# A change to a kernel

A Trainium2 kernel in raw Bass. Each change is traced through the code before it is run; then its result is given, and at the end why.

## The inputs

From the reference program:

~~~python
D_MODEL = 1024
BATCH = 1
SEQ = 512
DEPTH = 2
HEAD_DIM = 64
N_HEADS_A = 8
N_HEADS_B = 8
N_KV_HEADS_B = 2
DILATED_BRANCHES = ((128, 1), (512, 4), (2048, 16))
WINDOW_B = 128
REL_BUCKETS = 32
REL_MAX_DIST = 1024
N_REL_HEADS = N_HEADS_A + N_HEADS_B
D_ATTN_IN = (3 * N_HEADS_A + N_HEADS_B + 2 * N_KV_HEADS_B) * HEAD_DIM
D_ATTN_OUT = (N_HEADS_A + N_HEADS_B) * HEAD_DIM
RWKV_HEAD = 64
RWKV_HEADS = D_MODEL // RWKV_HEAD
DECAY_LORA = 64
AAA_LORA = 64
GATE_LORA = 128
D_FF = 4 * D_MODEL
N_ATTN_LAYERS = (DEPTH + 1) // 2
N_RWKV_LAYERS = DEPTH // 2
NORM_EPS = 1e-6
GN_EPS = 64e-5
NEG_INF = -1e30
F32 = jnp.float32
DEPTH_2 = 1
PLE_DIM = 256
S5_WIDTH = 512
S5_GROUP = 16
S5_GROUPS = S5_WIDTH // S5_GROUP
S5_STATE = 64
S5_DT_MIN = 1e-3
S5_DT_MAX = 1e-1
LRU_WIDTH = 1280
LRU_HEADS = 10
LRU_HEAD_DIM = LRU_WIDTH // LRU_HEADS
LRU_C = 8.0
CONV_WIDTH = 4
IN_COLS = 2 * S5_WIDTH + 2 * LRU_WIDTH + 2 * D_MODEL
_drawn_inputs = setup_inputs
def setup_inputs(seed=0):
    out = dict(first_inputs(seed))
    for name, value in second_inputs(seed + 1).items():
        if name != "x":
            out[name + "_2"] = value
    return out
def setup_inputs(seed=0):
    import zlib
    import numpy as np
    out = dict(_drawn_inputs(seed))
    spreads = {}
    factors = {'attn_sink': 8.0,
     'rk_gn_b': 4.613,
     'rk_w1': 5.709,
     'rk_w2': 6.013,
     's5_a_re_2': 64.0,
     's5_a_im_2': 37.576,
     's5_log_dt_2': 45.056,
     's5_b_re_2': 52.864,
     's5_b_im_2': 54.632,
     's5_c_re_2': 52.768,
     's5_c_im_2': 51.952,
     'conv_b_2': 5.697,
     'lru_b_a_2': 44.761,
     'lru_b_x_2': 8.0,
     'g_post_2': 2.849}
    for name, (base, spread) in spreads.items():
        noise = np.random.default_rng([zlib.crc32(name.encode()), seed]).standard_normal(out[name].shape)
        drawn = base * np.exp(spread * noise) if base else spread * noise
        out[name] = __import__('jax').numpy.asarray(drawn.astype(out[name].dtype))
    for name, factor in factors.items():
        out[name] = (out[name] * factor).astype(out[name].dtype)
    return out
~~~

## The kernel

This version passes the check below. Parts that the changes do not touch are left out, as marked.

~~~python
# ... lines 1 to 4 stand in the diff
P = 128
SEQ = 512
D = 1024
DT = D // P
FF = 4 * D
FT = FF // P
HEAD = 64
NORM_EPS = 1e-6
GN_EPS = 64e-5
# ... lines 14 to 35 left out
SINK_W = 3 * P + SEQ
SINK_AT = 4
PAD = SEQ + 2
LPAD = SEQ + CONV - 1
F32 = mybir.dt.float32
# ... lines 41 to 44 left out
DENSE = [
    ("qk", 13, DT), ("v", 5, DT), ("attn_out", DT, DT),
    ("up0a", FT // 2, DT), ("down0a", DT, FT // 2), ("up0b", FT // 2, DT), ("down0b", DT, FT // 2),
    ("r", DT, DT), ("lora_w", 1, DT), ("k", DT, DT), ("lora_a", 1, DT), ("lora_g", 2, DT), ("rv", DT, DT), ("o", DT, DT),
# ... lines 49 to 55 stand in the diff
    first_block, first_tile, last_tile, split_count, lead_count = {}, {}, [], [], {}
    tile = split = 0
    for name, n, k in DENSE:
        first_block[name], first_tile[name] = len(last_tile), tile
        units = n * k
        for b in range(-(-units // UPB)):
# ... lines 62 to 65 left out
            split += name in SPLIT
# ... lines 67 to 69 left out
FIRST_BLOCK, FIRST_TILE, LAST_TILE, SPLIT_COUNT, LEAD_COUNT = plan()
SHAPE = {name: (n, k) for name, n, k in DENSE}
NBLOCKS = len(LAST_TILE)
IN_TILES = ([("s5x", x) for x in range(XT)] + [("lrux", x) for x in range(LT)] + [("gs", x) for x in range(DT)]
            + [("gl", x) for x in range(DT)] + [("s5g", x) for x in range(XT)] + [("lrug", x) for x in range(LT)])
IN_COLUMN = {"s5x": 0, "s5g": XT, "lrux": 2 * XT, "lrug": 2 * XT + LT, "gs": 2 * XT + 2 * LT, "gl": 2 * XT + 2 * LT + DT}
FOLDED = (2, 6)
# ... lines 77 to 82 stand in the diff
LOW_BY_VECTOR = []
# ... lines 84 to 89 stand in the diff
    return sum(1 if f in FOLDED else 6 if f in JOINED else 0 if f - 1 in JOINED else 2 if f % 2 else DT for f in range(n))
def crossed_sum(x):
    return 4 * x - 2 if x else 1
def added_sums(x):
# ... lines 94 to 117 left out
for _name, _n in [("eps", 4), ("mean", 4), ("ident", P), ("head_sum", P), ("center", CH), ("iota", SEQ), ("carry", SEQ),
# ... lines 119 to 123 left out
def constants():
    c = np.zeros((P, NCONST), np.float32)
    def put(name, a):
        c[:, CONSTS[name]:CONSTS[name] + a.shape[1]] = a
    heads = np.kron(np.eye(P // HEAD), np.ones((HEAD, HEAD)))
    put("mean", np.full((P, 4), 1.0 / D))
    put("head_sum", heads)
    put("ident", np.eye(P))
    put("iota", np.broadcast_to(np.arange(SEQ, dtype=np.float32), (P, SEQ)))
    put("carry", np.broadcast_to(np.arange(SEQ) % CH != 0, (P, SEQ)))
    row, col = np.arange(CH)[:, None], np.arange(CH)[None, :]
    def both(m):
        return np.concatenate([m, m], axis=0)
    def level(rows_first, l):
        w = 1 << l
        same = (row // (2 * w)) == (col // (2 * w))
        low, high = (row, col) if rows_first else (col, row)
        return same & (low // w % 2 == 0) & (high // w % 2 == 1)
    put("eye", both(np.eye(CH)))
    put("center", both(np.eye(HEAD) - 1.0 / HEAD))
# ... lines 144 to 150 stand in the diff
    n = np.abs(d)
    nf = np.maximum(n, 1).astype(np.float32)
    large = 8 + (np.log(nf / np.float32(8)) / np.float32(np.log(1024 / 8)) * np.float32(8)).astype(np.int32)
    bucket = np.where(d > 0, 16, 0) + np.where(n < 8, n, np.minimum(large, 15))
    onehot = np.zeros((32, 2 * SEQ), np.float32)
# ... lines 156 to 158 left out
    line_a = np.where(count > 0, np.log(np.maximum(count, 1)), NEG)
    line_b = np.where(n <= 128, 0.0, NEG)
    lines = np.concatenate([np.broadcast_to(line_a, (8, 2 * SEQ)), np.broadcast_to(line_b, (8, 2 * SEQ))])
    return onehot, lines.astype(np.float32)
def program(nc, t, out):
    ctx = ExitStack()
    with ctx:
# ... lines 166 to 168 left out
        def sem(name):
            if name not in sems:
                sems[name] = ctx.enter_context(nc.semaphore(name))
            return sems[name]
        def rounded(name, buf, width, first=0, dtype=F32R):
            return nc.alloc_sbuf_tensor_at(name, [P, width], dtype, offset=nc.lookup_mloc(buf).addr + 4 * first)
        ring = sb("ring", RING * BLOCK)
# ... lines 176 to 200 left out
        def take_parts(name, width):
            value, low = take(width), rounded(name + "_lo", arena, width, top[0] - width)
            return value, low, take_rounded(name + "_hi", width)
        def bank(b, width=SEQ):
            return ps[:, b * SEQ:b * SEQ + width]
        def out_bank(name, j):
            return bank(j if LEAD <= j < LED.get(name, 0) else (FIRST_TILE[name] + j) % 2)
        def tile(buf, i):
            return buf[:, bass.ts(i, SEQ)]
# ... lines 210 to 215 left out
        def const(name, i=0, width=P):
            return consts[:, CONSTS[name] + i * width:CONSTS[name] + (i + 1) * width]
# ... lines 218 to 249 left out
        def derived(at, n=1):
# ... lines 251 to 257 left out
        bias = [take(SINK_W) for _ in range(4)]
# ... lines 259 to 280 left out
        k_mix_hi = rounded("k_mix_hi", arena, DT * SEQ, top[0])
        y_hi = rounded("y_hi", arena, DT * SEQ, top[0])
        kk = take(DT * SEQ)
        kTr = take(DT * SEQ)
        r_mix_hi = rounded("r_mix_hi", arena, DT * SEQ, top[0])
# ... lines 286 to 288 left out
        lora2 = take(6 * P)
        pair0 = top[0]
        r_mix_lo = rounded("r_mix_lo", arena, DT * SEQ, top[0])
# ... lines 292 to 305 stand in the diff
        o_sb, dev = beside[2:4], beside[4:6]
        joined = [arena[:, pair0 + (8 + 2 * d) * SEQ:pair0 + (10 + 2 * d) * SEQ].rearrange("p (n s) -> p n s", n=2)
                  for d in range(2)]
        for d in range(2):
            R[d]["Ma"], R[d]["alT"] = over_mixes[8 + 2 * d], over_mixes[9 + 2 * d]
            R[d]["M0"], R[d]["M1"] = [over_mixes[14:16], beside[0:2]][d]
            R[d]["Q"], R[d]["step"], R[d]["S"] = R[d]["Ma"], R[d]["alT"], R[d]["T"]
# ... lines 313 to 373 left out
        y_ready, y_taken = sem("y_ready"), sem("y_taken")
# ... lines 375 to 377 left out
        def _(sp):
            def slot_free(b):
                if b in LEAD_COUNT:
                    sp.wait_ge(sem("lead_used"), LEAD_COUNT[b])
                else:
                    sp.wait_ge(y_ready, LAST_TILE[b])
            def stream(first, end):
                b = first
                while b < end:
                    step, m = None, 1
                    while b >= RING and b + RING * (m + 1) <= end:
# ... lines 389 to 395 left out
                        step, m = min(gaps), m + 1
                    if m >= 2:
                        with sp.Fori(0, m) as i:
                            for j in range(RING):
                                sp.wait_ge(y_ready, i * step + LAST_TILE[b + j - RING])
# ... lines 401 to 422 left out
            def load_bias(i, half):
                for e in range(2):
                    head = i * 2 + e if half == 0 else i + 8 + 4 * e
                    src = bass.AP(lines_dram, head * (2 * SEQ), [[1, P], [1, SINK_W]])
                    sp.dma_start(bias[2 * half + e], src).then_inc(sem(f"bias_landed_{2 * half + e}"), 16)
# ... lines 428 to 440 left out
            sp.wait_ge(y_ready, FIRST_TILE["r"])
# ... lines 442 to 451 left out
            sp.wait_ge(y_ready, t0)
# ... lines 453 to 475 left out
        def _(pe):
            def dense(name, rhs, steps=1, rhs_ready=None, after=None, lead=None, midway=None):
# ... lines 478 to 481 left out
                def product(i, j, x):
# ... lines 483 to 494 left out
                    if name in SPLIT:
                        high, low = rhs(x)
# ... lines 497 to 507 left out
                def step(i):
                    first = 0
                    if lead is not None:
                        first = wide or LEAD
                        for x in range(k):
                            lead(x)
                            for j in range(first):
# ... lines 515 to 517 left out
                                if x == k - 1:
                                    mm.then_inc(y_ready, 1)
                                elif wide and (x * wide + j) % UPB == UPB - 1:
                                    mm.then_inc(sem("lead_used"), 1)
                    for j in range(first, per):
# ... lines 523 to 527 left out
                        mm.then_inc(y_ready, 1)
# ... lines 529 to 605 left out
            dense("qk", lambda x: (tile(attn_u_hi, x), u_lo_tile(x)), lead=split_tile(0))
# ... lines 607 to 641 left out
            pe.wait_ge(y_taken, FIRST_TILE["qk"] + DT + 1)
            scores(0)
            t0, b0 = FIRST_TILE["v"], FIRST_BLOCK["qk"]
            for j in range(5):
# ... lines 646 to 649 left out
                for tok in range(4):
                    for x in range(DT):
                        at = (b % RING) * BLOCK + x * P
                        y = bank((t0 + j) % 2)[:, tok * P:(tok + 1) * P]
                        high = attn_u_hi[:, x * SEQ + tok * P:x * SEQ + (tok + 1) * P]
                        low = u_lo[:, x * PAD + 1 + tok * P:x * PAD + 1 + (tok + 1) * P]
# ... lines 656 to 659 left out
                mm.then_inc(y_ready, 1)
            pe.wait_ge(y_taken, FIRST_TILE["attn_out"])
# ... lines 662 to 671 left out
            dense("attn_out", lambda x: (tile(attnT_hi, x), tile(attnT_lo, x)),
                  rhs_ready=lambda j, x: pe.wait_ge(sem("attn_split"), 2 * (x % 4) + x // 4 + 1) if j == 0 else None,
                  midway=summed_squares(1))
# ... lines 675 to 691 left out
            def head_norm(x):
                pe.wait_ge(sem("kk_squared"), x + 1)
                if x >= 2:
                    pe.wait_ge(sem("kk_clamped"), x - 1)
                nc.tensor.matmul(bank(4 + x % 2), const("head_sum"), sq[:, x % 2 * SEQ:(x % 2 + 1) * SEQ],
                                 start=True, stop=True).then_inc(sem("kk_summed"), 1)
            def hidden_product(n, step, d, b):
                k = 2 * step + d
                rows = slice(d * HEAD, (d + 1) * HEAD) if step < 2 else slice(0, P)
# ... lines 701 to 703 left out
            def first_hidden(step):
                if step == 0:
                    pe.wait_ge(sem("lora2_landed"), 16)
                else:
                    pe.wait_ge(sem("z_taken"), 2 * step)
                for d in range(2):
                    hidden_product(first, step, d, 3)
            first, last = (lambda per, c=0: c), (lambda per, c=0: (DT - 1) * per + c)
            def beside_values(j, x):
                at = j * DT + x
# ... lines 714 to 720 stand in the diff
                    pe.wait_ge(sem("mixed"), DT * m + x + 1)
# ... lines 722 to 736 stand in the diff
            pe.wait_ge(sem("kk_ready"), DT)
            def each(out, a, b):
                for c in range(NCH):
# ... lines 740 to 743 left out
            def each_turned(out, a, by="eye"):
                for c in range(NCH):
                    for e in range(2):
                        rows, at = slice(e * HEAD, (e + 1) * HEAD), slice(c * CH, (c + 1) * CH)
                        mm = nc.tensor.matmul(out[rows, at], a[rows, at], const(by, 0, CH)[rows, :],
                                              start=True, stop=True)
                return mm
            def each_scored(d, F):
                for c in range(NCH):
                    for e in range(2):
                        rows, crossed, at = slice(e * HEAD, (e + 1) * HEAD), slice((1 - e) * HEAD, (2 - e) * HEAD), slice(c * CH, (c + 1) * CH)
                        chain = nc.tensor.matmul(B[d][crossed, at], F["al"][rows, at], F["be"][rows, at], start=True, stop=True)
                        if c == NCH - 1 and e == 1:
                            chain.then_inc(sem("scores_ready"), 1)
                        direct = nc.tensor.matmul(C[d][rows, at], F["ka"][rows, at], F["al"][rows, at], start=True, stop=True)
# ... lines 759 to 767 left out
                        mm = nc.tensor.matmul(A[d][crossed, at], F["al"][rows, at], const("eye", 0, CH)[rows, :], start=True, stop=True)
# ... lines 769 to 801 left out
            def pair(parity, n, prev, nxt):
                F = feats[parity]
# ... lines 804 to 825 left out
                for l in range(1, LEVELS):
# ... lines 827 to 839 left out
                    for d in range(2):
# ... lines 841 to 857 left out
                        if l == 3:
# ... lines 859 to 866 left out
                            each_stacked([C[d], O[d]], F[d], F[d]["ro"]).then_inc(sem("scores_ready"), 1)
# ... lines 868 to 882 left out
                            mm = nc.tensor.matmul(B[d][e * HEAD:(e + 1) * HEAD, at], F[d][("ka", "be")[e]][:, at], v_u[d][e][:, at],
                                                  start=j == 0, stop=True, skip_group_check=True)
# ... lines 885 to 895 left out
                        mm = nc.tensor.matmul(O[d][rows, at], R[d]["S"][rows, at], F[d]["ro"][rows, at],
                                              start=False, stop=True, skip_group_check=True)
# ... lines 898 to 948 left out
                            mm = nc.tensor.matmul(B[d][rows, at], R[d]["step"][rows, at], R[d]["S"][rows, at],
                                                  start=False, stop=True, skip_group_check=True)
# ... lines 951 to 974 left out
            def s5_in(p):
# ... lines 976 to 979 left out
                pe.wait_ge(y_taken, FIRST_TILE["w_in"] + max(p // 2 + 1, LED["w_in"]))
# ... lines 981 to 1006 left out
            dense("w_in", lambda x: (tile(in_u_hi, x), u_lo_tile(x)), lead=split_tile(3), after=s5_slot)
            t0, b0 = FIRST_TILE["lru"], FIRST_BLOCK["lru"]
            for n in range(2 * LT):
# ... lines 1010 to 1015 left out
                nc.tensor.matmul(bank((t0 + n) % 2), ring[:, at:at + P], conv[n // 2], start=True, stop=True
                                 ).then_inc(y_ready, 1)
# ... lines 1018 to 1032 left out
        def _(act):
# ... lines 1034 to 1037 left out
            def split_high(b, i=0, step=0):
                slot = slice(b % RING * BLOCK, (b % RING + 1) * BLOCK)
                act.wait_ge(landed[b % RING], i * (16 * step // RING) + 16 * (b // RING + 1))
                nc.scalar.activation(ring_hi[:, slot], ring[:, slot], ACT.Copy).then_inc(sem("weights_high"), 1)
# ... lines 1042 to 1050 left out
            def root_mean(n):
# ... lines 1052 to 1054 left out
                nc.scalar.activation(root(n), bank(7)[:, 0:BLOCKS], ACT.Sqrt, bias=const("eps", 0, 1)).then_inc(sem("rms_ready"), 1)
            def joined_root(n):
                act.wait_ge(sem("sq_summed"), sums_before(n))
                nc.scalar.activation(root(n), joined_square, ACT.Sqrt).then_inc(sem("rms_ready"), 1)
            def pre_norm(n):
                for x in range(DT):
# ... lines 1061 to 1064 left out
                    if n in FOLDED:
                        g = col("norm_g", n * DT + x)
                        nc.scalar.activation(tile(mlp_u_hi, x), tile(h, x), ACT.Copy, scale=g).then_inc(sem("u_high"), 1)
# ... lines 1068 to 1070 left out
            def take_out(name, n, dst=wbuf, splits=0, splits_next=False):
                for x in range(DT):
# ... lines 1073 to 1076 left out
                    act.wait_ge(y_ready, FIRST_TILE[name] + x + 1)
# ... lines 1078 to 1082 left out
            def take_tile(name, x, dst, func=ACT.Copy, **kw):
                act.wait_ge(y_ready, FIRST_TILE[name] + x + 1)
# ... lines 1085 to 1099 left out
            nc.scalar.activation(derived(MAG, ST), derived(X_, ST), ACT.Exp).then_inc(sem("s5_exp"), 1)
            nc.scalar.activation(tmp(0), derived(X_, ST), ACT.Tanh, scale=0.5).then_inc(sem("s5_exp"), 1)
            act.wait_ge(sem("lam_abs"), 1)
            nc.scalar.activation(tmp(10)[:, 0:LT], tmp(9)[:, 0:LT], ACT.Exp, scale=-1.0).then_inc(sem("s5_exp"), 1)
            nc.scalar.activation(tmp(1), derived(TH_, ST), ACT.Sin).then_inc(sem("s5_exp"), 1)
            nc.scalar.activation(tmp(2), derived(TH_, ST), ACT.Sin, scale=0.5).then_inc(sem("s5_exp"), 1)
            for x in range(DT):
# ... lines 1107 to 1111 left out
                act.wait_ge(y_ready, FIRST_TILE["qk"] + x + 1)
                nc.scalar.activation(by_block(tile(qT, x))[:, :, ::-1], by_block(bank((FIRST_TILE["qk"] + x) % 2)), ACT.Copy,
                                     scale=float(HEAD) ** -0.5).then_inc(y_taken, 1)
            for x in range(5):
                split_high(DT + x + AHEAD)
                take_tile("qk", DT + x, tile(kT, x))
# ... lines 1118 to 1154 left out
            def turn_table(j):
# ... lines 1156 to 1160 left out
                nc.scalar.activation(c, a, ACT.Sin, scale=TWO_PI / 2).then_inc(sem("table_step"), 1)
                nc.scalar.activation(sn, a, ACT.Sin, scale=TWO_PI).then_inc(sem("table_step"), 1)
# ... lines 1163 to 1165 left out
                nc.scalar.activation(c, c, ACT.Copy, scale=-2.0, bias=1.0).then_inc(sem("table_step"), 1)
                act.wait_ge(sem("table_step"), 4 * j + 4)
                act.dma_start(tables_dram[j], cs).then_inc(sem(f"table_stored_{j % 2}"), 16)
            def mlp(n, first_norm):
# ... lines 1170 to 1172 left out
                def positive(j, i=0):
                    name = f"up{n}{'ab'[j // (FT // 2)]}"
                    t0 = FIRST_TILE[name] + j % (FT // 2)
                    act.wait_ge(y_ready, i * 8 + (t0 + 1))
# ... lines 1177 to 1182 left out
                for half, part in enumerate("ab"):
# ... lines 1184 to 1200 left out
                    for x in range(DT):
                        for b in range(b0 + 2 * x + AHEAD, b0 + 2 * x + 2 + AHEAD):
                            split_high(b)
                        if half == 0:
                            if n == 1 and x:
                                turn_table(2 * x - 1 if x < DT - 1 else 2 * x - 2)
                            act.wait_ge(y_ready, t0 + x + 1)
# ... lines 1208 to 1210 left out
                        else:
# ... lines 1212 to 1214 left out
                            nc.scalar.activation(joined_tile(2, x), tile(wbuf, x), ACT.Square, scale=g).then_inc(sem("sq_ready"), 1)
# ... lines 1216 to 1225 left out
            def mix_start(m, x):
                if m == 0:
                    act.wait_ge(sem("normed"), normed_before(3) + 2 * x + 2)
                if x == 0 and m in (3, 4):
                    act.wait_ge(y_ready, FIRST_TILE["r"] + DT)
                if x == 0 and m == 5:
                    act.wait_ge(y_ready, FIRST_TILE["k"] + DT)
# ... lines 1233 to 1235 left out
            def mix_high(m, x):
                act.wait_ge(sem("mixed"), m * DT + x + 1)
                nc.scalar.activation(tile(mix_parts[m][0], x), tile(mixes[m], x), ACT.Copy).then_inc(sem("mix_high"), 1)
            def mix_starts(m):
                for x in range(DT):
                    mix_start(m, x)
                    if m == 0:
                        mix_high(m, x)
                        if x >= 4:
                            split_high(FIRST_BLOCK["r"] + x)
            def take_split(name, dst, after, beside=None, early=0):
                b0 = FIRST_BLOCK[name]
                wide = LED[name]
                for b in range(b0 + RING + early, b0 + wide + AHEAD):
                    split_high(b)
                for x in range(DT):
                    if wide <= x < DT - AHEAD:
                        split_high(b0 + x + AHEAD)
                    if after is not None and x >= DT - AHEAD:
                        split_high(FIRST_BLOCK[after] + x + AHEAD - DT)
# ... lines 1256 to 1258 left out
            def k_mix_beside(x):
# ... lines 1260 to 1262 left out
                if x == DT - 1:
                    for y in range(3):
                        mix_high(2, y)
            def lora_mixes_beside(x):
                for y in (2 * x, 2 * x + 1):
                    mix_start(3 + y // DT, y % DT)
            def kk_square(x):
                if x >= 2:
# ... lines 1271 to 1279 stand in the diff
                if step == 0:
                    nc.scalar.activation(F[d]["ka"], z, ACT.Sigmoid, bias=pair_col("w0", n, d)
                                         ).then_inc(sem("z_taken"), 1)
                elif step == 1:
                    nc.scalar.activation(F[d]["be"], z, ACT.Sigmoid, bias=pair_col("a0", n, d)
# ... lines 1285 to 1287 left out
            def features(n, F, step, b=3):
                for d in range(2):
                    feature(n, F, step, d, b)
            def decays(n, F, d):
                act.wait_ge(sem("decay_scanned"), n(2, d + 1))
                nc.scalar.activation(F[d]["ka"], F[d]["ro"], ACT.Exp, scale=DECAY).then_inc(sem("decays_ready"), 1)
# ... lines 1294 to 1299 stand in the diff
            mix_starts(1)
            take_split("r", rT, "k", k_mix_beside, LED["r"] + AHEAD - RING)
            split_high(FIRST_BLOCK["k"] + AHEAD)
            mix_high(2, 3)
            take_tile("lora_w", 0, lo_w, ACT.Tanh)
            mix_high(2, 4)
            split_high(FIRST_BLOCK["k"] + AHEAD + 1)
            for x in range(5, DT):
# ... lines 1308 to 1345 stand in the diff
            def out_logs(n):
                for d in range(2):
                    act.wait_ge(sem("var_ready"), n(2, d + 1))
                    nc.scalar.activation(dev[d], bank(4 * d + 3), ACT.Ln, scale=1.0 / HEAD, bias=const("eps", 1, 1)
                                         ).then_inc(sem("deviation"), 1)
            def out_inverses(n):
                for d in range(2):
                    act.wait_ge(sem("deviation"), n(2, d + 1))
                    nc.scalar.activation(dev[d], dev[d], ACT.Exp, scale=-0.5).then_inc(sem("deviation_inverse"), 1)
# ... lines 1355 to 1361 left out
            def pair(parity, n, prev, nxt):
                F, G = feats[parity], feats[1 - parity]
# ... lines 1364 to 1403 left out
                for j in range(NCH - 1):
                    for d in range(2):
# ... lines 1406 to 1410 left out
                        nc.scalar.activation(R[d]["S"][:, to * CH:(to + 1) * CH], bank(4 * d + 1)[:, c * CH:(c + 1) * CH], ACT.Identity,
                                             scale=p_end[parity][d][:, c:c + 1]).then_inc(sem("state_ready"), 1)
# ... lines 1413 to 1437 left out
            for n, (name, x) in enumerate(IN_TILES):
# ... lines 1439 to 1443 left out
                act.wait_ge(y_ready, t0 + n + 1)
# ... lines 1445 to 1465 left out
            for x in range(LT):
                act.wait_ge(y_ready, t0 + 2 * x + 1)
                nc.scalar.activation(rate[x], bank((t0 + 2 * x) % 2), ACT.Sigmoid, bias=col("b_a", x)).then_inc(y_taken, 1)
                act.wait_ge(y_ready, t0 + 2 * x + 2)
                if x >= 2:
                    act.wait_ge(sem("lru_in"), x - 1)
                nc.scalar.activation(i_t[x % 2], bank((t0 + 2 * x + 1) % 2), ACT.Sigmoid, bias=col("b_x", x)).then_inc(y_taken, 1)
            def decay_rates(first, end):
                for x in range(first, end):
                    act.wait_ge(y_taken, t0 + 2 * x + 1)
                    nc.scalar.activation(lru_a[x], rate[x], ACT.Exp, scale=der[:, SP8 + x:SP8 + x + 1]).then_inc(sem("a_ready"), 1)
                    act.wait_ge(sem("a_ready"), x + 1)
                    nc.scalar.activation(rate[x], rate[x], ACT.Tanh, scale=der[:, SP4 + x:SP4 + x + 1]).then_inc(sem("tanh_ready"), 1)
            def glu_gate(x):
                at = FIRST_TILE["glu"] + 2 * x
                act.wait_ge(y_ready, at + 1)
                if x >= 1:
                    act.wait_ge(y_taken, at)
                nc.scalar.activation(sgt[x % 2], bank(at % 2), ACT.Tanh, scale=0.5).then_inc(y_taken, 1)
# ... lines 1485 to 1490 left out
            for x in range(LT):
                act.wait_ge(sem("tanh_ready"), x + 1)
                nc.scalar.activation(rate[x], rate[x], ACT.Sqrt).then_inc(sem("root_ready"), 1)
            glu_gate(3)
            act.wait_ge(y_ready, FIRST_TILE["w_bl"])
# ... lines 1496 to 1520 left out
            for x in range(DT):
                act.wait_ge(y_ready, FIRST_TILE["gate"] + x + 1)
# ... lines 1523 to 1532 left out
        def _(dve):
            V_ = nc.vector
# ... lines 1535 to 1541 left out
            def inverse_root(n):
# ... lines 1543 to 1545 left out
                V_.reciprocal(root_inverse(n), root(n)).then_inc(sem("root_inverted"), 1)
# ... lines 1547 to 1568 left out
            def crossed(n, x):
                dve.wait_ge(y_taken, FIRST_TILE["down0b" if n == 3 else "down1b"] + x + 1)
# ... lines 1571 to 1580 left out
            def joined_inverses(n):
# ... lines 1582 to 1589 left out
                V_.tensor_scalar(s, s, NORM_EPS, None, ALU.max).then_inc(sem("sq_summed"), 1)
# ... lines 1591 to 1594 left out
            def branch_added(n, x, normed):
                dve.wait_ge(sem("normed"), normed_before(n) + normed)
                V_.tensor_tensor(tile(h, x), tile(h, x), tile(wbuf, x), ALU.add).then_inc(sem("h_ready"), 1)
# ... lines 1598 to 1602 left out
            def split_low(name, x):
                b = FIRST_BLOCK[name] + x
                slot = slice(b % RING * BLOCK, (b % RING + 1) * BLOCK)
                dve.wait_ge(sem("weights_high"), SPLIT_COUNT[b])
                dve.wait_ge(sem("weights_split"), SPLIT_COUNT[b] - 1)
                V_.tensor_tensor(ring_lo[:, slot], ring[:, slot], ring_hi[:, slot].bitcast(F32), ALU.subtract
                                 ).then_inc(sem("weights_split"), 1)
# ... lines 1610 to 1629 left out
            TT, TS, STT = V_.tensor_tensor, V_.tensor_scalar, V_.scalar_tensor_tensor
# ... lines 1631 to 1638 left out
            TS(th, th, PI_BELOW, -PI_BELOW, ALU.min, ALU.max).then_inc(sem("s5_angles"), 1)
# ... lines 1640 to 1704 left out
            TS(mu0, mu0, -1.0, 1.0, ALU.mult, ALU.add).then_inc(sem("mu_ready"), 1)
            link(TS(der[:, OMKA:OMKA + DT], cs("k_a", DT), -1.0, 1.0, ALU.mult, ALU.add))
            link(TS(small[:, 24:32], cols[:, COLS["sink"] + 8:COLS["sink"] + 16], -1.0, None, ALU.mult))
            V_.tensor_copy(small[:, 40:41], der[:, OMKA:OMKA + 1]).then_inc(sem("s5c_ready"), 1)
# ... lines 1709 to 1723 left out
            def weights(n):
                r, at = n % 4, slice(SINK_AT, SINK_AT + key_width(n))
                dve.wait_ge(sem("p_ready"), n + 1)
                V_.reciprocal(small[:, 16 + r:17 + r], small[:, 8 + r:9 + r]).then_inc(sem("rden_ready"), 1)
                dve.wait_ge(sem("rden_ready"), n + 1)
                TS(p_sb[r][:, at], p_sb[r][:, at], small[:, 16 + r:17 + r], None, ALU.mult).then_inc(sem("p_scaled"), 1)
# ... lines 1730 to 1755 left out
            def mlp(n, first_norm):
# ... lines 1757 to 1768 left out
                for half, part in enumerate("ab"):
                    if half == 0:
# ... lines 1771 to 1776 left out
                        TS(root(first_norm), bank(7)[:, 0:BLOCKS], NORM_EPS, None, ALU.add).then_inc(sem("rms_ready"), 1)
# ... lines 1778 to 1793 left out
                for x in range(DT):
                    if x >= 2:
                        joined_added(first_norm + 1, x - 1)
                    dve.wait_ge(y_ready, t0 + x + 1)
# ... lines 1798 to 1804 left out
            def mix_low(m, x):
                dve.wait_ge(sem("mix_high"), DT * (m // 2) + x + 1)
                high, low = mix_parts[m]
                TT(tile(low, x), tile(mixes[m], x), tile(high, x).bitcast(F32), ALU.subtract).then_inc(sem("mix_split"), 1)
# ... lines 1809 to 1816 left out
            for y in range(DT + 2):
# ... lines 1818 to 1829 left out
                if y in (3, 4):
                    split_low("r", y - 1)
                if y in (7, 8):
                    split_low("r", y - 3)
            split_low("r", 6)
# ... lines 1835 to 1860 stand in the diff
            dve.wait_ge(sem("kk_ready"), DT)
            def ends(a, d):
                return chunks(a)[:, :, CH - 1] if d == 0 else chunks(a)[:, :, 0]
            def decay_sums(n, F, d):
                r = F[d]
                dve.wait_ge(sem("z_taken"), n(6, 1 + d))
                src, dst = (r["ka"], r["ro"]) if d == 0 else (r["ka"][:, ::-1], r["ro"][:, ::-1])
                V_.tensor_tensor_scan(dst, const("carry", 0, SEQ), src, 0.0, ALU.mult, ALU.add
                                      ).then_inc(sem("decay_scanned"), 1)
            def kd_factor(n, F, d):
                dve.wait_ge(sem("z_taken"), n(6, 3 + d))
                TS(F[d]["kd"], F[d]["be"], pair_col("k_a", n), der[:, bass.ds(n(1, OMKA), 1)], ALU.mult, ALU.add
                   ).then_inc(sem("kd_factor"), 1)
            def decayed_kk(n, F, ends_at, d):
                r = F[d]
                to, at, first = [(slice(1, CH), slice(0, CH - 1), 0), (slice(0, CH - 1), slice(1, CH), CH - 1)][d]
                al, by = chunks(r["al"]), chunks(pair_tile(kk, n))
                dve.wait_ge(sem("decays_ready"), n(4, 2 * (d + 1)))
                V_.tensor_copy(ends_at[d], ends(r["ro"], d)).then_inc(sem("p_end_ready"), 1)
                STT(out=al[:, :, to], in0=chunks(r["ro"])[:, :, at], scalar=-1.0, in1=by[:, :, to],
                    op0=ALU.mult, op1=ALU.mult)
                TS(al[:, :, first], by[:, :, first], -1.0, None, ALU.mult).then_inc(sem("al_ready"), 1)
            def decayed_r(n, F, d):
                dve.wait_ge(sem("p_end_ready"), n(2, d + 1))
                dve.wait_ge(sem("al_ready"), n(2, d + 1))
                TT(F[d]["ro"], F[d]["ro"], pair_tile(rT, n), ALU.mult).then_inc(sem("features_v"), 1)
# ... lines 1887 to 1889 left out
                STT(out=r["kd"], in0=r["kd"], scalar=pair_col("r_k", n), in1=pair_tile(rT, n), op0=ALU.mult,
                    op1=ALU.mult).then_inc(sem("bonus_terms"), 1)
# ... lines 1892 to 1895 left out
            def out_bonus(n, F, d):
                dve.wait_ge(sem("bonus_ready"), n(2, d + 1))
                TT(F[d]["al"], pair_tile(vTr, n), bank(4 * d + 2), ALU.mult).then_inc(sem("bonus_done"), 1)
# ... lines 1899 to 1917 left out
            def pair(parity, n, prev, nxt):
                F, G = feats[parity], feats[1 - parity]
                for d in range(2):
                    dve.wait_ge(sem("l_copied"), n(2, d + 1))
                    dve.wait_ge(sem("tt_filled"), n(2, d + 1))
# ... lines 1923 to 1925 left out
                    V_.transpose(R[d]["T"], R[d]["TT"]).then_inc(sem("t_started"), 1)
# ... lines 1927 to 1933 left out
                for l in range(1, LEVELS):
                    for d in range(2):
# ... lines 1936 to 1939 left out
                        V_.copy_predicated(old, own.bitcast(mybir.dt.int32), new).then_inc(sem("t_updated"), 1)
                        if l < LEVELS - 1:
                            dve.wait_ge(sem("t_updated"), n(10, k + 1))
                            V_.transpose(R[d]["TT"], R[d]["T"]).then_inc(sem("t_turned"), 1)
# ... lines 1944 to 1966 left out
                V_.tensor_copy(chunks(R[1]["Q"]), parts(1)[:, :, 1, :]).then_inc(sem("inner_added"), 1)
                for e in range(2):
                    ins = V_.tensor_copy(of_head(chunks(v_u[1][e]), 1 - e), of_head(parts(1), 1 - e)[:, :, 0, :])
                ins.then_inc(sem("inner_added"), 1)
                eye = const("eye", 0, CH).unsqueeze(1).to_broadcast([P, NCH - 2, CH])
                for d in range(2):
                    dve.wait_ge(sem("inner_ready"), n(8, 5 + d))
                    TT(chunks(R[d]["step"])[:, 1:NCH - 1], chunks(bank(4 * d + 2))[:, 1:NCH - 1], eye, ALU.add
                       ).then_inc(sem("inner_added"), 1)
                for d in range(2):
                    dve.wait_ge(sem("inner_ready"), n(8, 7 + d))
                    used = slice(1, NCH) if d == 0 else slice(0, NCH - 1)
                    ro = chunks(F[d]["ro"])[:, used]
                    TT(ro, ro, chunks(bank(4 * d))[:, used], ALU.add).then_inc(sem("inner_added"), 1)
# ... lines 1981 to 1987 left out
                    decayed_kk(nxt, G, p_end[1 - parity], 1)
                    decayed_r(nxt, G, 1)
                out_bonus(n, F, 1)
# ... lines 1991 to 1996 stand in the diff
                kd_factor(first, feats[0], d)
            for d in range(2):
                decayed_kk(first, feats[0], p_end[0], d)
# ... lines 2000 to 2087 left out
            def glu_pair(x):
# ... lines 2089 to 2093 left out
                dve.wait_ge(y_ready, t0 + 2 * x + 2)
# ... lines 2095 to 2111 left out
            for x in range(DT):
                recurrence(x + 2)
                dve.wait_ge(y_ready, t0 + x + 1)
# ... lines 2115 to 2119 left out
            for x in range(DT):
                dve.wait_ge(y_ready, t0 + x + 1)
# ... lines 2122 to 2149 left out
        def _(pool):
# ... lines 2151 to 2154 left out
            def split_low(b, i=0, step=0):
                slot = slice(b % RING * BLOCK, (b % RING + 1) * BLOCK)
                if b - 1 in LOW_BY_VECTOR:
                    assert step == 0
                    pool.wait_ge(sem("weights_split"), SPLIT_COUNT[b] - 1)
                pool.wait_ge(sem("weights_high"), i * step + SPLIT_COUNT[b])
                G.tensor_tensor(ring_lo[:, slot], ring[:, slot], ring_hi[:, slot].bitcast(F32), ALU.subtract
                                ).then_inc(sem("weights_split"), 1)
            def split_stream(first, end):
                assert (end - first) % RING == 0
                with pool.Fori(0, (end - first) // RING) as i:
                    for j in range(RING):
                        split_low(first + j, i, RING)
            for b in range(FIRST_BLOCK["attn_out"] + AHEAD):
                split_low(b)
# ... lines 2170 to 2172 left out
                    pool.wait_ge(sem("p_ready"), 16 * i)
                for r in range(4):
                    head = i + 4 * (r % 2)
                    G.tensor_copy(s_sb[r][:, SINK_AT - 1:SINK_AT], small[:, 24 + head:25 + head]).then_inc(sem("sink_placed"), 1)
# ... lines 2177 to 2183 stand in the diff
            def features(n, F, d):
                r = F[d]
                pool.wait_ge(sem("kd_factor"), n(2, d + 1))
                G.tensor_tensor(r["kd"], r["kd"], pair_tile(kTr, n), ALU.mult).then_inc(sem("kd_ready"), 1)
                G.tensor_tensor(r["be"], r["be"], pair_tile(kk, n), ALU.mult).then_inc(sem("rate_kk"), 1)
                pool.wait_ge(sem("decays_ready"), n(4, 2 * (d + 1)))
                pool.wait_ge(sem("rate_kk"), n(2, d + 1))
                G.tensor_tensor(r["be"], r["be"], r["ka"], ALU.mult).then_inc(sem("be_ready"), 1)
                pool.wait_ge(sem("be_ready"), n(2, d + 1))
                pool.wait_ge(sem("kd_ready"), n(2, d + 1))
                G.tensor_tensor(r["ka"], r["ka"], r["kd"], ALU.mult).then_inc(sem("features_p"), 1)
            def units(d):
                eye = const("eye", 0, CH).unsqueeze(1).to_broadcast([P, NCH, CH])
# ... lines 2197 to 2206 left out
                        units(d)
                    features(nxt, feats[1 - parity], 1)
            first = lambda per, c=0: c
            pool.wait_ge(sem("kk_ready"), DT)
            features(first, feats[0], 0)
            features(first, feats[0], 1)
            for d in range(2):
                units(d)
            over_pairs(pair)
            split_stream(FIRST_BLOCK["o"], FIRST_BLOCK["w_in"])
            b0 = FIRST_BLOCK["w_in"]
            split_low(b0)
            split_low(b0 + 1)
            pool.wait_ge(y_ready, FIRST_TILE["w_in"])
            G.memset(lrux.rearrange("p (t n) -> p t n", t=LT)[:, :, 0:CONV - 1], 0.0).then_inc(sem("conv_zeroed"), 1)
            for b in range(b0 + 4, b0 + 8):
                split_low(b)
# ... lines 2224 to 2227 left out
            for x in range(DT):
# ... lines 2229 to 2233 left out
                if x >= 5 and x < DT - 1:
                    split_low(FIRST_BLOCK["w_out"] + x - 5)
            for x in range(2, DT + 2):
                split_low(FIRST_BLOCK["w_out"] + x)
            b0 = FIRST_BLOCK["gate"]
            for x in range(2, DT):
                split_low(b0 + x)
# ... lines 2241 to 2250 left out
def lay_out(**inputs):
# ... lines 2252 to 2256 left out
    qk = np.concatenate([wi[:, 0:na], wi[:, 3 * na:4 * na][:, order], wi[:, na:2 * na], wi[:, 4 * na:4 * na + P]], axis=1)
# ... lines 2258 to 2263 left out
    w_in = units(a["w_in_2"][0])
# ... lines 2265 to 2272 left out
        for part, at in (("a", slice(0, half)), ("b", slice(half, FF))):
# ... lines 2274 to 2322 left out
~~~

## The check

Each version is built for the chip and then run in the instruction-level simulator with its race detector on. The run must end, and the outputs must be finite and agree with the reference within bounds. A version can fail by a data race, a semaphore race, a deadlock, NaN or inf, wrong values, a read of memory that it has not written, or a refusal by the build. The simulator fills memory that was never written with NaN and refuses most reads of bytes that still belong to an earlier tile.

## Change 1, to the kernel above

~~~diff
--- before.py
+++ after.py
@@ -1,4 +1,5 @@
 from contextlib import ExitStack
+import math
 import numpy as np
 import concourse.bass as bass
 from concourse import mybir
@@ -49,7 +50,7 @@
     ("up1a", FT // 2, DT), ("down1a", DT, FT // 2), ("up1b", FT // 2, DT), ("down1b", DT, FT // 2),
     ("w_in", 2 * XT + 2 * LT + 2 * DT, DT), ("lru", 2 * LT, 1), ("glu", 2 * XT, XT), ("w_bs", DT, XT), ("w_bl", DT, LT), ("w_out", DT, DT), ("ple", DT, PLE // P), ("gate", DT, DT),
 ]
-SPLIT = {"qk", "v", "attn_out", "r", "k", "o", "w_in", "up0a", "down0a", "up0b", "down0b", "up1a", "down1a", "up1b", "down1b",
+SPLIT = {"qk", "v", "attn_out", "r", "k", "rv", "o", "w_in", "up0a", "down0a", "up0b", "down0b", "up1a", "down1a", "up1b", "down1b",
          "w_out", "ple", "gate"}
 LED = {"up0a": 3, "r": 6, "k": 3, "up1a": 3, "w_in": 4}
 def plan():
@@ -77,6 +78,8 @@
 JOINED = (3, 7)
 MIXES = [("r", 0), ("lora_w", 1), ("k", 2), ("lora_a", 4), ("lora_g", 5), ("rv", 3)]
 NORM_STEPS = 6
+HIDDEN_AT = (31, 34, 50)
+KK_SHIFT = 16
 LATE_TABLES = 3
 LEAD = 2
 WIDE = 3
@@ -84,6 +87,7 @@
 LOW_BY_VECTOR += [FIRST_BLOCK["gate"] + b for b in range(2)]
 LOW_BY_VECTOR += [FIRST_BLOCK["r"] + b for b in range(2, DT)] + [FIRST_BLOCK["k"] + b for b in range(4)]
 LOW_BY_VECTOR += [FIRST_BLOCK["w_in"] + b for b in range(2, 4)]
+LOW_BY_VECTOR += [FIRST_BLOCK["rv"]]
 def normed_before(n):
     return DT * (n - sum(f < n for f in FOLDED))
 def means_before(n):
@@ -144,7 +148,7 @@
     put("incl", np.concatenate([both(row <= col), both(row >= col)], axis=1))
     put("strict", np.concatenate([both(row < col), both(row > col)], axis=1))
     put("level", np.concatenate([both(level(d == 1, l)) for d in range(2) for l in range(LEVELS)], axis=1))
-    put("eps", np.broadcast_to(np.array([NORM_EPS, GN_EPS, 0.0, 1.0], np.float32), (P, 4)))
+    put("eps", np.broadcast_to(np.array([NORM_EPS, GN_EPS, 0.5 * KK_SHIFT * math.log(2.0), 1.0], np.float32), (P, 4)))
     return c
 def bias_constants():
     d = np.arange(2 * SEQ) - (SEQ - 1)
@@ -292,14 +296,15 @@
         k_mix_lo = rounded("k_mix_lo", arena, DT * SEQ, top[0] + DT * SEQ)
         mix_r, mix_k = [take(DT * SEQ) for _ in range(2)]
         mixes = [mix_r, kTr, mix_k, mix_r, vTr, mix_k]
-        mix_parts = {0: (r_mix_hi, r_mix_lo), 2: (k_mix_hi, k_mix_lo)}
+        v_mix_hi, v_mix_lo = r_mix_lo, k_mix_lo
+        mix_parts = {0: (r_mix_hi, r_mix_lo), 2: (k_mix_hi, k_mix_lo), 5: (v_mix_hi, v_mix_lo)}
         top[0] = pair0
         ring_hi_values = rounded("ring_hi_values", ring_hi, RING * BLOCK, dtype=F32)
         of_u, of_ring, of_ring_hi = [[b[:, n * SEQ:(n + 1) * SEQ] for n in range(RING * BLOCK // SEQ)]
                                      for b in (u, ring, ring_hi_values)]
         over_mixes = [take(SEQ) for _ in range(2 * DT)]
         beside = [take(SEQ) for _ in range((ARENA - top[0]) // SEQ - 1)] + [spare[:, :]]
-        FEATURES = ["al", "ro", "ka", "be", "kd", "g"]
+        FEATURES = ["ka", "be", "ro", "kd", "al", "g"]
         homes = [of_u + of_ring_hi[4:], of_ring_hi[0:4] + over_mixes[0:8]]
         feats = [[{name: home[6 * d + n] for n, name in enumerate(FEATURES)} for d in range(2)] for home in homes]
         R = [{"T": over_mixes[12 + d], "L": of_ring[4 + d], "X": of_ring[6 + d], "TT": of_ring[d]} for d in range(2)]
@@ -714,7 +719,7 @@
                 if at % NORM_STEPS == 0 and at < DT * NORM_STEPS:
                     head_norm(at // NORM_STEPS)
                 for step in range(3):
-                    if at == DT * NORM_STEPS + 5 * step:
+                    if at == HIDDEN_AT[step]:
                         first_hidden(step)
             for m, (name, _) in enumerate(MIXES):
                 def mix_ready(x):
@@ -722,15 +727,20 @@
                 def mix_once(j, x):
                     if j == 0:
                         mix_ready(x)
-                    if name == "rv":
-                        beside_values(j, x)
                 def parts_ready(x):
                     pe.wait_ge(sem("mix_split"), DT * (m // 2) + x + 1)
+                def value_parts(j, x):
+                    if j == 0:
+                        parts_ready(x)
+                    beside_values(j, x)
                 if name in ("r", "k"):
                     high, low = mix_parts[m]
                     dense(name, lambda x: (tile(high, x), tile(low, x)), lead=parts_ready)
                 elif name == "lora_g":
                     dense(name, lambda x: tile(mixes[m], x), lead=mix_ready)
+                elif name == "rv":
+                    high, low = mix_parts[m]
+                    dense(name, lambda x: (tile(high, x), tile(low, x)), rhs_ready=value_parts)
                 else:
                     dense(name, lambda x: tile(mixes[m], x), rhs_ready=mix_once)
             pe.wait_ge(y_taken, FIRST_TILE["o"])
@@ -1271,9 +1281,12 @@
                     act.wait_ge(sem("kk_summed"), x - 1)
                 nc.scalar.activation(sq[:, x % 2 * SEQ:(x % 2 + 1) * SEQ], tile(kTr, x), ACT.Square,
                                      scale=col("k_k", x)).then_inc(sem("kk_squared"), 1)
-            def kk_root(x):
+            def kk_inverse(x):
                 act.wait_ge(sem("kk_clamped"), x + 1)
-                nc.scalar.activation(tile(kk, x), tile(kk, x), ACT.Sqrt).then_inc(sem("kk_root"), 1)
+                nc.scalar.activation(tile(kk, x), tile(kk, x), ACT.Ln).then_inc(sem("kk_log"), 1)
+                act.wait_ge(sem("kk_log"), x + 1)
+                nc.scalar.activation(tile(kk, x), tile(kk, x), ACT.Exp, scale=-0.5, bias=const("eps", 2, 1)
+                                     ).then_inc(sem("kk_inverse"), 1)
             def feature(n, F, step, d, b=3):
                 act.wait_ge(sem("z_ready"), n(6, 2 * step + d + 1))
                 z = bank(4 * d + b)
@@ -1294,6 +1307,8 @@
                 act.wait_ge(sem("decays_ready"), n(4, 2 * d + 1))
                 nc.scalar.activation(F[d]["ro"], F[d]["ro"], ACT.Exp, scale=-DECAY).then_inc(sem("decays_ready"), 1)
             def take_value(x):
+                if x + 3 < DT:
+                    split_high(FIRST_BLOCK["rv"] + x + 3)
                 take_tile("rv", x, tile(vTr, x))
             first, last = (lambda per, c=0: c), (lambda per, c=0: (DT - 1) * per + c)
             mix_starts(0)
@@ -1308,38 +1323,46 @@
                 mix_high(2, x)
             take_split("k", kTr, None, lora_mixes_beside)
             mix_starts(5)
+            split_high(FIRST_BLOCK["rv"])
             take_tile("lora_a", 0, lo_a)
-            act.wait_ge(y_taken, FIRST_TILE["lora_g"])
+            split_high(FIRST_BLOCK["rv"] + 1)
             kk_square(0)
             kk_square(1)
+            for x in range(5):
+                mix_high(5, x)
+            split_high(FIRST_BLOCK["rv"] + 2)
             for x in range(2):
                 take_tile("lora_g", x, lo_g[x], ACT.Sigmoid)
-            kk_root(0)
+            for x in range(5, DT):
+                mix_high(5, x)
+            nc.scalar.preload_act_table_set("natural_log_exp_and_others")
+            kk_inverse(0)
             kk_square(2)
             take_value(0)
-            kk_root(1)
+            kk_inverse(1)
             kk_square(3)
-            kk_root(2)
+            kk_inverse(2)
             kk_square(4)
             take_value(1)
-            kk_root(3)
+            kk_inverse(3)
             kk_square(5)
             take_value(2)
-            kk_root(4)
+            kk_inverse(4)
             kk_square(6)
             take_value(3)
-            kk_root(5)
+            kk_inverse(5)
             kk_square(7)
-            kk_root(6)
-            take_value(4)
-            kk_root(7)
-            take_value(5)
             features(first, feats[0], 0)
             features(first, feats[0], 1)
-            take_value(6)
+            take_value(4)
+            nc.scalar.preload_act_table_set("natural_log_exp_and_others")
+            kk_inverse(6)
+            kk_inverse(7)
+            take_value(5)
             for d in range(2):
                 decays(first, feats[0], d)
             features(first, feats[0], 2)
+            take_value(6)
             take_value(7)
             def taken(dst, src, name):
                 nc.scalar.activation(dst, src, ACT.Copy).then_inc(sem(name), 1)
@@ -1835,26 +1858,26 @@
             for m, (_, c) in enumerate(MIXES):
                 if m == 0:
                     continue
-                for x in range(DT + 1 + 2 * (m == 2)):
+                for x in range(DT + 1 + 2 * (m in (2, 5))):
                     if x < DT:
                         mix_back(m, c, x)
                     if 1 <= x <= DT:
                         mix_ahead(m, c, x - 1)
-                    if m == 2 and x >= 3:
+                    if m in (2, 5) and x >= 3:
                         mix_low(m, x - 3)
+                    if m == 5 and x == 4:
+                        split_low("rv", 0)
                     if m == 1 and x == 4:
                         split_low("r", 7)
                     if m == 2 and x in (0, 3, 7, DT + 2):
                         split_low("k", (0, 3, 7, DT + 2).index(x))
-            for n in range(DT + 2):
+            for n in range(DT + 1):
                 if n < DT:
                     dve.wait_ge(sem("kk_summed"), n + 1)
-                    TS(tile(kk, n), bank(4 + n % 2), 1e-24, None, ALU.max).then_inc(sem("kk_clamped"), 1)
-                if 1 <= n <= DT:
-                    dve.wait_ge(sem("kk_root"), n)
-                    V_.reciprocal(tile(kk, n - 1), tile(kk, n - 1)).then_inc(sem("kk_inverse"), 1)
-                if n >= 2:
-                    x = n - 2
+                    TS(tile(kk, n), bank(4 + n % 2), 2.0 ** KK_SHIFT, 2.0 ** KK_SHIFT * 1e-24, ALU.mult, ALU.max
+                       ).then_inc(sem("kk_clamped"), 1)
+                if n >= 1:
+                    x = n - 1
                     dve.wait_ge(sem("kk_inverse"), x + 1)
                     STT(out=tile(kk, x), in0=tile(kTr, x), scalar=col("k_k", x), in1=tile(kk, x),
                         op0=ALU.mult, op1=ALU.mult).then_inc(sem("kk_ready"), 1)
@@ -1991,6 +2014,7 @@
                 if prev:
                     y_low(prev)
             first, last = (lambda per, c=0: c), (lambda per, c=0: (DT - 1) * per + c)
+            dve.wait_ge(y_ready, FIRST_TILE["rv"] + 5)
             for d in range(2):
                 decay_sums(first, feats[0], d)
             for d in range(2):
@@ -2177,7 +2201,7 @@
             for b in range(FIRST_BLOCK["attn_out"] + AHEAD, FIRST_BLOCK["up0a"]):
                 split_low(b)
             split_stream(FIRST_BLOCK["up0a"], FIRST_BLOCK["r"])
-            for name in ("r", "k"):
+            for name in ("r", "k", "rv"):
                 for x in range(DT):
                     if FIRST_BLOCK[name] + x not in LOW_BY_VECTOR:
                         split_low(FIRST_BLOCK[name] + x)
~~~

### Trace

1. Hunks in order:
 - `import math`.
 - "rv" joins `SPLIT`.
 - `HIDDEN_AT`, `KK_SHIFT` are new.
 - `LOW_BY_VECTOR` gains rv's first block.
 - `eps` column 2 goes from 0.0 to 8·ln 2.
 - `v_mix_hi, v_mix_lo` alias `r_mix_lo, k_mix_lo`; `mix_parts[5]` is new.
 - `FEATURES` is reordered.
 - PE: first_hidden at 31, 34, 50; rv runs on split operands.
 - ACT: Sqrt becomes Ln then Exp (`kk_log`, `kk_inverse`); rv `split_high`s are added; one `y_taken` wait goes; take_value/kk/features/decays are reordered.
 - DVE: `mix_low(5, ·)`, `split_low("rv", 0)`, scaled clamp, reciprocal removed, new wait `FIRST_TILE["rv"] + 5`.
 - Pool: rv low parts.

2. Block numbers. The `DENSE` counts with 8 units per block give qk 0-12, v 13-17, attn_out 18-25, the MLP 26-89, r 90-97, lora_w 98, k 99-106, lora_a 107, lora_g 108-109, rv 110-117, o 118. `of_u` having eight tiles and the uses of `of_ring` fit RING = 4. So 110 is in slot 2, 111 in slot 3, 112 in 0, 113 in 1, 114-117 in 2, 3, 0, 1. A slot is two SEQ tiles, so `of_ring_hi[4:6]` is slot 2 and `[6:8]` is slot 3.

3. Do the new mix parts overwrite live data? `mix_r` is taken at `pair0`, the address of `r_mix_lo`, so `v_mix_hi` lies over lora_a's mix. `mix_high(5, x)` stands on ACT after `take_tile("lora_a", ...)`, whose wait on `y_ready` shows that PE finished lora_a. `v_mix_lo` is `mix_k` itself, and `mix_low` subtracts in place, as it does for m = 2. lora_g reads `vTr`, untouched until take_value(0), which follows lora_g's takes.

4. Counts. `mix_low(5, x)` waits `mix_high >= DT * (5 // 2) + x + 1` = 17+x; m = 0 and m = 2 gave 16. PE's `parts_ready` uses the same 17+x on `mix_split`. The DVE loop now runs x = 0..10: mix_low(5,0) at x=3, mix_low(5,7) at x=10.

5. Can DVE and ACT block each other there? At x=3 DVE needs mix_high(5,0), which needs `mixed` 41, given at x=1. mix_high(5,7) needs `mixed` 48, from mix_ahead at x=8, while DVE at x=8 needs only mix_high(5,5), backed by `mixed` 46 at x=6. ACT's `split_high(112)` needs block 108 free, that is lora_g tile 0, which needs m=4 mixes and the lora_a take, both already passed. It proceeds.

6. Low-part turns. DVE's block 110 waits for `weights_split` at its count minus 1, so all of k is done. Pool's 111 meets `b - 1 in LOW_BY_VECTOR` and waits for 110. Later blocks are Pool's own, and o's first block has 117 before it, so the `step == 0` assert is not reached. Is overwriting `ring_hi`/`ring_lo` slot 2 safe? `split_high(110)` waits for the landing, and the load waits for `LAST_TILE[106]`, the last k tile; DVE waits for that split.

7. The removed `act.wait_ge(y_taken, FIRST_TILE["lora_g"])` ordered ACT's kTr writes before `kk_square`. What replaces it? `take_tile("lora_a")` waits on a tile in a two-bank rotation. Reusing its bank requires the tile two before it, k tile 6, to be taken. PE's wait is in left-out lines, but without one the banks could not alternate. Thus kTr 0 and 1 are complete for kk_square(0) and (1). kTr 7 is needed only at kk_square(7), after the lora_g takes, whose tile 0 reuses k tile 7's bank.

8. PE and ACT interleaving in rv. Head norms fall at 0, 6, ..., 42. Tile 0 needs only kk_squared 2. ACT then does kk_inverse(0), kk_square(2), take_value(0). Tile 1 holds norm 2 at 12: kk_squared 3 and clamped 1, both met. Middle: take_value(3) needs tile 3, which holds norm 5 at 30 (kk_square(5) precedes) and first_hidden(0) at 31. features step 0 follows and gives z_taken 2; first_hidden(1) at 34 waits for 2, then features step 1 gives 4. Norm 6 at 36 needs kk_squared 7, issued. take_value(4) needs tile 4, ending at 39. Norm 7 at 42 has kk_square(7). kk_inverse(7) follows; tile 5 ends at 47. Step 2 at 50 needs z_taken 4 and tile 4 taken; both stand earlier. Every wait is met.

9. Weight splits within it: take_value(x) splits block x+3. take_value(1) splits 114, whose slot needs tile 0 done; take_value(4) splits 117, needing tile 3. Each tile's split stands before the take that needs it.

10. Do features land on ring_hi while rv uses it? Home 0, d=1: ka and be are `of_u[6]`, `[7]`; ro and kd are `of_ring_hi[4]`, `[5]` (slot 2, last block 114, tile 4); al and g are `[6]`, `[7]` (slot 3, last block 115, tile 5).
 - ro and kd are first written by decay_sums and kd_factor, after `dve.wait_ge(y_ready, FIRST_TILE["rv"] + 5)`, so tile 4 is done.
 - al d=1 is written after `decays_ready` 4; ACT's decays stand after take_value(5), so tile 5 is done.
 - g is written by ACT in step 2, also after take_value(5).
 - ka and be land in `u` only after mix_high(5,7) waited for `mixed` 48, so the mixing no longer reads it.
 - Home 1, in slots 0-1 and `over_mixes[0:8]`, is first written in `pair`, after take_value(7) on ACT.

11. Decays now precede take_value(6). Does Pool's `units`, taken to fill `TT` = `of_ring[0:2]` (raw slot 0, block 116), come too soon? Block 116's raw weights are read by ACT's split_high and then Pool's own split_low, both before it; a split product takes the high and low copies. The body of units and the product lines are left out.

12. `kk_inverse`: the value is s·2^16, floored at 6.55e-20. Ln, then exp(-0.5·ln + 8·ln 2) = 256/(256·sqrt s), the old inverse root. The in-place Exp waits for `kk_log`; DVE waits for `kk_inverse`. `const("eps", 2, 1)` is a [P, 1] bias, legal for ScalarE per the Trainium skill's ScalarE page. The same page puts exp and ln together in the preloaded set. Printed uses of eps are columns 0 and 1; whether a left-out line used column 2 as zero cannot be seen.

13. DVE's clamp reads one PSUM operand, legal. PE reuses bank 4+x%2 only after kk_clamped x-1, as before.

14. No printed line yields a fault. The riskiest access is DVE's decay_sums writing `ro` over `ring_hi` slot 2, closed by the wait for rv tile 4, with slot 3 closed by take_value(5). Residual doubt lies in the unseen users of eps column 2 and of the low ring. The forecast is a pass.

Verdict before the run: it passes the check (chance of passing: 77 in 100).

### Result

The version failed with a data race.

~~~text
RaceCondition: Single-core race (core 0)
WRITE(ring) without proper synchronization with prior op READ(ring_lo_49) which is PE instruction #3714, but this WRITE is only synchronized with PE instructions through #3712.
Prior Instruction I-4961 :  PE Matmult out=[dt.float32@ps_set:[[4096, 128], [1, 512]]] in=[dt.float32r@r_mix_lo_61_set:[[4096, 128], [1, 512]], dt.float32r@ring_lo_49_set:[[4096, 128], [1, 128]]] start_tensor_calc=False stop_tensor_calc=False tile_size=(128, 128) tile_position=(0, 0) 
Current Instruction I-23116 :  PL TensorCopy out=[dt.float32@ring_set:[[4096, 128], [1, 512]]] in=[dt.float32@consts_set+1352:[[2440, 128], [0, 8], [1, 64]]]  update:S[tt_filled]++1
~~~

## Trying a fix

The message names a Pool copy of `eye` into 512 columns of `ring`, updating `tt_filled`: `units`, filling `TT` = `of_ring[d]`. The earlier PE matmul #3714 reads `ring_lo` with `r_mix_lo`, now `v_mix_hi`; Pool is ordered only after #3712. The low weights therefore occupy the raw ring's bytes, against step 11's separate copies. `of_ring[0:2]` is slot 0, and rv block 116 is 116 % 4 = 0, used by tile 6. Pool reaches `units` through `decays_ready`, and the change moved `decays` ahead of `take_value(6)`, leaving only tile 5 known finished. Likely #3714 opens tile 6. Pool must wait for PE before both fills. Waiting at Pool keeps ACT's new order. Other printed early writes have covers: `ro`, `kd` by tile 4, `al`, `g` by `take_value(5)`.

~~~diff
--- before.py
+++ after.py
@@ -2235,4 +2235,5 @@
             features(first, feats[0], 0)
             features(first, feats[0], 1)
+            pool.wait_ge(y_ready, FIRST_TILE["rv"] + DT)
             for d in range(2):
                 units(d)
~~~

The count `FIRST_TILE["rv"] + DT` is reached when PE ends rv tile 7, so all reads of block 116 precede both fills. Pool has issued every rv low part of its own by then, and ACT's splits and takes need nothing from `units`, so no cycle appears. PE's later increments of `y_ready` follow the counted ones. Doubt remains over unseen users of eps column 2, and over a later race or wrong value that the first stop hid. A pass is likely. Chance of passing: 82 in 100.

The patched version passed the check.

The pass confirms that a Pool wait on PE before `units` closes the reported race and that no second fault was hidden behind it; that #3714 opens tile 6 is still an inference, and the patched version was not run on a chip. The patch cures the fault with more order than needed: both `TT` tiles lie in slot 0, last read by tile 6, so a count one lower would do for these fills. The body of `units` is left out, so whether it writes anything else that tile 7 reads cannot be seen. It gives up filling them during tile 7. Moving `take_value(6)` back ahead of `decays` is another place to mend.

## Why change 1 failed

A write over bytes that another engine reads needs a semaphore path from the last of those reads. Before the change ACT ran `take_value(6)`, which waits for `y_ready` at `FIRST_TILE["rv"] + 7`, ahead of `decays`, so Pool inherited tile 6's end. A chip could be harmed too: the Trainium skill's architecture page says engines synchronise only through semaphores, so identity values could enter tile 6's weights.

The trace in hindsight. Step 11 went wrong. It asked the right question about `units` and `of_ring[0:2]`, then closed it with "a split product takes the high and low copies", treating the low copy as bytes separate from raw slot 0. That was assumed. The line that defines `ring_lo` is left out, but the printed helper `take_parts` puts `name + "_lo"` on the value's own bytes, and step 3 itself found `mix_low` subtracting in place; both hinted at a low part made in place.

The step opened with "Decays now precede take_value(6)" but did not ask what the old order had given Pool. Ordering behind the two splits of block 116 says nothing about PE's later reads of it.

Step 10 followed the `ring_hi` features to tiles 4 and 5 correctly. Step 14 named the low ring as a residual doubt and still forecast a pass; its other doubt, a left-out user of eps column 2, produced no failure in the patched version's run.

To carry over. When a take is moved behind an instruction whose semaphore another engine waits on, list what that engine inherited through it, and check its next writes against the last PE read of those bytes under every alias, in-place low parts included.
